# A change to a kernel

A Trainium2 kernel in raw Bass. Each change is traced through the code before it is run; then its result is given, and at the end why.

## The inputs

From the reference program:

~~~python
D_MODEL = 1024
BATCH = 1
SEQ = 512
DEPTH = 1
ROPE_THETA = 500000.0
EPS = 1e-6
Q_BLOCK = 128
NEG = -1e30
MLA_HEADS = 8
MLA_NOPE = 64
MLA_ROPE = 32
MLA_QK = MLA_NOPE + MLA_ROPE
MLA_V = 64
MLA_Q_LORA = 768
MLA_KV_LORA = 256
NSA_HEADS = 8
NSA_KV_GROUPS = 2
NSA_REP = NSA_HEADS // NSA_KV_GROUPS
NSA_HEAD = 64
NSA_ROT = NSA_HEAD // 4
CMP_LEN = 32
CMP_STRIDE = 16
CMP_HIDDEN = 256
SEL_LEN = 64
SEL_TOP = 8
SEL_Q_BLOCK = 64
WINDOW = 256
N_NSA_BRANCH = 3
FORCE_BONUS = 1e4
KV_W = NSA_KV_GROUPS * NSA_HEAD
N_BRANCH = 2
D_FF = -(-8 * D_MODEL // (3 * 256)) * 256
N_MOD = 6
IN_SIZES = (MLA_Q_LORA, MLA_KV_LORA, MLA_ROPE, NSA_HEADS * NSA_HEAD,
            KV_W, KV_W, KV_W, KV_W, KV_W, KV_W,
            NSA_HEADS * N_NSA_BRANCH, D_MODEL, D_MODEL)
D_IN = sum(IN_SIZES)
DEPTH_2 = 2
HEAD_DIM = 64
N_HEADS = D_MODEL // HEAD_DIM
N_HEADS_A = N_HEADS // 4
N_HEADS_B = N_HEADS // 4
N_HEADS_C = N_HEADS - N_HEADS_A - N_HEADS_B
WIDTH_A = N_HEADS_A * HEAD_DIM
def setup_inputs(seed=0):
    out = dict(first_inputs(seed))
    for name, value in second_inputs(seed + 1).items():
        if name != "x":
            out[name + "_2"] = value
    return out
def setup_inputs(seed=0):
    import zlib
    import numpy as np
    out = dict(_drawn_inputs(seed))
    spreads = {}
    factors = {'norm1_gain': 8.0,
     'mla_q_a_gain': 8.0,
     'mla_kv_a_gain': 8.0,
     'mla_q_gain': 8.0,
     'mla_k_gain': 8.0,
     'nsa_q_gain': 8.0,
     'nsa_kc_gain': 8.0,
     'nsa_ks_gain': 8.0,
     'nsa_kw_gain': 8.0,
     'cmp_pos_k': 8.0,
     'cmp_w1_k': 3.048,
     'cmp_w2_k': 3.172,
     'cmp_pos_v': 4.097,
     'norm2_gain': 7.092,
     'g_mix_2': 2.992,
     'lambda_k1_2': 4.108,
     'lambda_q2_2': 2.84,
     'g_diff_2': 42.848,
     'g_ffn_2': 7.945,
     'conv_b_2': 15.498,
     'g_final_2': 22.924}
    for name, (base, spread) in spreads.items():
        noise = np.random.default_rng([zlib.crc32(name.encode()), seed]).standard_normal(out[name].shape)
        drawn = base * np.exp(spread * noise) if base else spread * noise
        out[name] = __import__('jax').numpy.asarray(drawn.astype(out[name].dtype))
    for name, factor in factors.items():
        out[name] = (out[name] * factor).astype(out[name].dtype)
    return out
~~~

## The kernel

This version passes the check below. Parts that the changes do not touch are left out, as marked.

~~~python
import math
from contextlib import ExitStack
import numpy as np
import concourse.bass as bass
from concourse import mybir
D_MODEL, SEQ = 1024, 512
P = 128
KD = D_MODEL // P
TT = SEQ // P
LAYERS = 2
MLA_HEADS, MLA_NOPE, MLA_ROPE, MLA_V = 8, 64, 32, 64
MLA_QK = MLA_NOPE + MLA_ROPE
Q_LORA, KV_LORA = 768, 256
HEADS, GROUPS, HD = 8, 2, 64
REP = HEADS // GROUPS
ROT = HD // 4
# ... lines 17 to 20 left out
WINDOW = 256
# ... lines 22 to 25 left out
NEG = 1e30
N_MOD = 6
TAIL = 312
TAIL_VW, TAIL_G, TAIL_PE = 128, 256, 280
THETA = 500000.0
LAM_INIT = [0.8 - 0.6 * math.exp(-0.3 * layer) for layer in range(LAYERS)]
DIFF = 32
N_IN, N_TAIL, N_QB, N_KVB, N_GATE, N_OM, N_ON, N_WOUT = 8, 2, 3, 1, 8, 2, 2, 4
# ... lines 34 to 43 left out
        self.order = []
# ... lines 45 to 53 left out
        self.at = {p: j for j, p in enumerate(self.order)}
        total = len(self.order)
        self.slot = [j % RING for j in range(total - 4)] + [4, 5, 6, 7]
        self.before, held = [], {}
# ... lines 58 to 60 left out
        self.after = {before: j for j, before in enumerate(self.before) if before is not None}
# ... lines 62 to 64 left out
        for what, _ in self.order:
# ... lines 66 to 79 left out
        self.sums = 4 * HALVED + 4 * PAIRS * layer + 4 * inputs
# ... lines 81 to 87 left out
        self.first = (PLAIN + PAIRS) * layer
        self.split_parts = FB * (1 + layer)
        self.whole_hi = self.up + PLAIN - HALVED - 1 - layer - 10 * (1 + layer)
        self.parts = KD * 4 + 4 + (KD + 4) * layer
# ... lines 92 to 111 left out
        self.base = COUNTS[layer].up - N_IN2 - N_WOUT
# ... lines 113 to 118 left out
        self.sums = COUNTS[layer].sums - 4 * IN_HALVED
# ... lines 120 to 156 left out
def build(nc, xT_d, slabs_d, ada_d, c_d, cols_d, rows_d, consts_d, strips_d, pos_d, cpos_d,
          cmpw_d, cmpp_d, cmpw2_d, out_d):
    f32, f32r, i32 = mybir.dt.float32, mybir.dt.float32r, mybir.dt.int32
    ALU, ACT, AX = mybir.AluOpType, mybir.ActivationFunctionType, mybir.AxisListType
    ds = bass.ds
    ctx = ExitStack()
    with ctx:
        def sb(name, shape, dt=f32):
# ... lines 165 to 167 left out
        xT = sb("xT", [P, KD, SEQ])
# ... lines 169 to 174 stand in the diff
        consts = sb("consts", [P, NCONST])
        strip2 = sb("strip2", [P, SEQ])
# ... lines 177 to 181 left out
        small = sb("small", [P, 64])
# ... lines 183 to 188 left out
        def at(name, offset, shape, dt=f32):
            n = 4 * int(np.prod(shape[1:]))
            assert offset + n <= arena_size, (name, offset + n)
            return nc.alloc_sbuf_tensor_at(name, shape, dt, offset=arena_at + offset)
        z_tail = at("z_tail", 0, [P, TT, TAIL])
# ... lines 194 to 213 left out
        c_junk = at("c_junk", 106368, [P, HD])
# ... lines 215 to 226 stand in the diff
        cmpp = sb("cmpp", [P, 2, CMP_CHUNKS])
# ... lines 228 to 230 left out
        c_hi = at("c_hi", 37760, [P, KD, SEQ], f32r)
        c_lo = at("c_lo", 54144, [P, KD, SEQ], f32r)
# ... lines 233 to 242 left out
        O_mla = at("O_mla", 4992, [P, TT, MLA_HEADS * MLA_V])
# ... lines 244 to 247 left out
        OmT_hi = at("OmT_hi", 32768, [P, 4, SEQ], f32r)
        OmT_lo = at("OmT_lo", 40960, [P, 4, SEQ], f32r)
        g_hi = at("g_hi", 70528, [P, KD, SEQ], f32r)
        g_lo = at("g_lo", 86912, [P, KD, SEQ], f32r)
        OnT_hi = at("OnT_hi", 70528, [P, 4, SEQ], f32r)
        OnT_lo = at("OnT_lo", 78720, [P, 4, SEQ], f32r)
        mrg = at("mrg", 86912, [P, KD, SEQ])
        m_hi = at("m_hi", 0, [P, KD, SEQ], f32r)
        m_lo = at("m_lo", 16384, [P, KD, SEQ], f32r)
# ... lines 257 to 274 left out
        w_sums = [s_low[:, 0], s_low[:, 1]] + [aux[:, 1, 512 * i:512 * i + 512].rearrange("p (k f) -> p k f", k=4)
# ... lines 276 to 284 stand in the diff
        rope_2 = at("rope_2", 114688, [P, 4, 512])
# ... lines 286 to 291 left out
        O2 = at("O2", 100352, [P, TT, D_MODEL])
        lam_junk = at("lam_junk", 120832, [P, DIFF])
        diag = at("diag", 116736, [P, P])
# ... lines 295 to 301 stand in the diff
# ... lines 302 to 315 left out
        def row(name, i=0, n=None):
            a, m = ROWS[name]
# ... lines 318 to 324 stand in the diff
        lam_c = small[:, 2:3]
# ... lines 326 to 357 left out
        nsa_turned, nsa_act, nsa_dve = sem("nsa_turned"), sem("nsa_act"), sem("nsa_dve")
# ... lines 359 to 368 left out
        mla_turned, mla_act, mla_dve = sem("mla_turned"), sem("mla_act"), sem("mla_dve")
# ... lines 370 to 373 left out
        turned = sem("turned")
        turned_act, turned_dve = sem("turned_act"), sem("turned_dve")
        scores_ready, scores_masked, probs_ready = sem("scores_ready"), sem("scores_masked"), sem("probs_ready")
        probsT_ready, copied_act, copied_dve = sem("probsT_ready"), sem("copied_act"), sem("copied_dve")
        pv_done, out_used = sem("pv_done"), sem("out_used")
# ... lines 379 to 754 left out
        def meeting(name, eng, at_):
            def meet(n=1):
                for _ in range(n):
                    at_.meets += 1
                    eng.drain().then_inc(arrived[name], 1)
                    for other in ("pe", "act", "dve"):
                        eng.wait_ge(arrived[other], at_.meets)
# ... lines 762 to 765 left out
        S_BANKS, PT_BANKS, O_BANKS = 4, 2, 2
        M_SLOTS, P_SLOTS, PT_SLOTS, P_PAIRS = 2, 4, 3, 8
        FILL = (1, 1, 1, 1, 1)
        FILL_2 = ()
# ... lines 770 to 785 stand in the diff
                for t in tiles:
# ... lines 787 to 810 left out
                turn, at_step = 0, []
                for v, t in enumerate(self.values):
                    turn = max(turn, due[t])
                    if v >= PT_SLOTS + PT_BANKS:
                        turn = max(turn, at_step[v - PT_SLOTS - PT_BANKS] + 3)
                    at_step.append(turn)
                    self.turns.setdefault(turn, []).append(v)
                    self.pvs.setdefault(turn + 2, []).append(v)
                    self.takes.setdefault(turn + 3, []).append(v)
# ... lines 820 to 827 stand in the diff
            if slot < P_SLOTS:
# ... lines 829 to 832 left out
        def on_vector(jb, j):
            return j == TT - 1 and jb["vector"]
# ... lines 835 to 853 stand in the diff
                        O_mla[:, :, 64 * h:64 * h + 64], causal, turned_by=h + 1) for h in range(MLA_HEADS)]
        mla_turns = []
        for h in range(MLA_HEADS):
            mla_turns.append((lambda tt, h=h: q_m[:, tt, MLA_QK * h:MLA_QK * h + MLA_QK], mla_q[h]))
            mla_turns.append((lambda tt, h=h: kv_x[:, tt, h, 0:MLA_QK], mla_k[h]))
# ... lines 859 to 890 stand in the diff
                a, d = a + len(acts), d + len(dves)
                out.append((a, d))
            return out
        def nsa_sources(n):
# ... lines 895 to 925 stand in the diff
            meet = meeting("pe", pe, at_)
# ... lines 927 to 951 left out
            def part_waits(n=KD):
                base = at_.part
                at_.part += n
                return lambda k: pe.wait_ge(part_low, base + k + 1)
# ... lines 956 to 1057 left out
            def slab_features(slot, nk, n, hi_k, lo_k, bank_of, start, stop, ready=None, bank_ready=None,
                              order=None, banks_signal=False, after=None, first_signal=None):
                wh, wl = slab_view(w_hi, slot, nk, n), slab_view(w_lo, slot, nk, n)
                steps = ([(k, b) for b in order for k in range(nk)] if order
                         else [(k, b) for k in range(nk) for b in range(n // 128)])
                for k, b in steps:
                    if ready and b == 0:
                        ready(k)
                    if bank_ready and k == 0:
                        bank_ready(b)
                    bs = slice(128 * b, 128 * b + 128)
                    last = three(PS[:, bank_of(b), :], wh[:, k, bs], wl[:, k, bs], hi_k(k), lo_k(k),
                                 start and k == 0, stop and k == nk - 1)
                    if banks_signal and k == nk - 1 and b < n // 128 - 1:
                        last.then_inc(bank_done, 1)
                    if first_signal and k == nk - 1 and b == 0:
                        last.then_inc(first_signal, 1)
                    if after and k == nk - 1:
                        after(b)
                last.then_inc(slab_used, 1)
# ... lines 1078 to 1084 stand in the diff
                                  after=after if s == n - 1 else None)
                    at_.slab += 1
            def project_halves(t):
                base, par = at_.slab, at_.slab % 2
# ... lines 1089 to 1095 left out
                for s in range(N_DOWN):
                    pe.wait_ge(slab_split, base + s + 1)
# ... lines 1098 to 1295 left out
            def attend(jobs, ring, s_banks=S_BANKS, banks_ready=None, also=None, fill=FILL):
                plan = Plan(jobs)
                g0, v0, m0, p0 = at_.tile, at_.value, at_.map, at_.pair
                copies, a, d, joined = [], at_.acopies, at_.dcopies, []
                for m, j, _ in plan.values:
# ... lines 1301 to 1306 left out
                    at_.pair += is_pair(jobs[m])
# ... lines 1308 to 1336 stand in the diff
                    for v in plan.turns.get(step, ()):
                        m, j, i = plan.values[v]
                        lo, nb = key_range(jobs[m], j)
                        if is_pair(jobs[m]):
                            pe.wait_ge(combined, joined[v])
                        else:
                            pe.wait_ge(probs_ready, g0 + i + 1)
# ... lines 1344 to 1388 left out
            def nsa_turn(n, bank):
                src = nsa_sources(n)
# ... lines 1391 to 1397 left out
                    nsa_turn(n, n)
# ... lines 1399 to 1404 stand in the diff
                pe.wait_ge(nsa_dve, 3)
                nsa_turn(REP, 1)
            def compressed_scores():
                pe.wait_ge(ckk_ready, 1)
                pe.wait_ge(nsa_act, 6)
                pe.wait_ge(nsa_dve, 6)
# ... lines 1411 to 1541 left out
            def om_bank_ready(b):
                if b < 4:
# ... lines 1544 to 1553 stand in the diff
                if early is None:
# ... lines 1555 to 1562 left out
            for layer in range(LAYERS):
# ... lines 1564 to 1566 left out
                def two_turned(n):
                    pe.wait_ge(turned_act, a0 + counts[n - 1][0])
# ... lines 1569 to 1614 left out
                def o2_banks(b):
                    if b < 3:
                        pe.wait_ge(scores_masked, at_.tile)
                    elif b == 3:
                        pe.wait_ge(turned_dve, base + KD)
# ... lines 1620 to 1622 left out
                    else:
                        pe.wait_ge(out_used, m0 + len(two_jobs))
                def last_turn(b):
# ... lines 1626 to 1636 stand in the diff
            meet()
        @block.scalar
        def _(act):
# ... lines 1640 to 1860 left out
            A(stats[0:N_PAIR, 48:49], stats[0:N_PAIR, 48:49], ACT.Sqrt, scale=1.0 / HD, bias=eps_c[0:N_PAIR]
# ... lines 1862 to 1873 stand in the diff
            act.drain()
# ... lines 1875 to 1912 left out
            def take_kv(tt):
                if tt < TT - 1:
                    act.wait_ge(kv_done, tt + 1)
                else:
                    act.wait_ge(slab_used, at_.slab + N_KVB)
                src = PS[:, (4 + 2 * tt) % 8:(4 + 2 * tt) % 8 + 2, :].rearrange("p b f -> p (b f)").rearrange(
                    "p (h d) -> p h d", d=MLA_NOPE + MLA_V)
                A(kv_x[:, tt, :, 0:MLA_NOPE], src[:, :, 0:MLA_NOPE], ACT.Copy)
                A(kv_x[:, tt, :, MLA_QK:], src[:, :, MLA_NOPE:], ACT.Copy).then_inc(kv_taken, 1)
            act.wait_ge(c_summed, 1)
            q_squares(0)
# ... lines 1924 to 1930 stand in the diff
                if step in (1, 2):
# ... lines 1932 to 1941 left out
                if step - 1 in mla_step and mla_step[step - 1] % 2 == 0:
                    n = mla_step[step - 1]
                    act.wait_ge(mla_turned, n + 1)
                    A(mla_turns[n][1], PS[0:MLA_QK, 3, :], ACT.Copy, scale=q_gain[0:MLA_QK, :]).then_inc(mla_act, 1)
# ... lines 1946 to 2232 left out
        def _(dve):
# ... lines 2234 to 2395 left out
            def attend(jobs, ring, s_banks=S_BANKS, also=None, late=None):
# ... lines 2397 to 2399 left out
                for step in range(plan.steps):
                    if step < n:
# ... lines 2402 to 2406 left out
                        V.tensor_tensor_reduce(out=masked_slot(ring, plan.masks[step], 128 * nb),
# ... lines 2408 to 2410 left out
                                               accum_out=negmax[:, step % 8:step % 8 + 1]).then_inc(scores_masked, 1)
                    if step in plan.joins:
                        dve.wait_ge(probs_ready, g0 + plan.joins[step][1][2] + 1)
# ... lines 2414 to 2416 left out
                    for v in plan.turns.get(step, ()):
# ... lines 2418 to 2420 left out
                        _, nb = key_range(jobs[m], j)
# ... lines 2422 to 2424 left out
                        V.tensor_copy(turned_slot(ring, v, 128 * nb),
# ... lines 2426 to 2434 stand in the diff
                at_.value += len(plan.values)
                at_.map += len(jobs)
            def join(ring, plan, jobs, tiles):
# ... lines 2438 to 2444 left out
                for _, j, i in tiles:
                    _, nb = key_range(jobs[m], j)
                    a, b = (probs_slot(ring, plan.slots[i - 1 + c], 128 * nb) for c in (0, 1))
# ... lines 2448 to 2459 stand in the diff
                    dve.drain().then_inc(out_used, 1)
                else:
                    for tt in range(TT):
                        V.scalar_tensor_tensor(out=jb["out"][:, tt, :], in0=o[:, tt, :], scalar=inv[:, tt:tt + 1],
                                               in1=jb["out"][:, tt, :], op0=ALU.mult, op1=ALU.add)
                    dve.drain().then_inc(out_used, 1)
# ... lines 2466 to 2519 left out
# ... lines 2520 to 2530 stand in the diff
# ... lines 2531 to 2591 left out
                V.tensor_scalar(c_kb[0:N_PAIR, HD * g:HD * g + HD], cr, group_mask[0:N_PAIR, g:g + 1], None, ALU.mult)
# ... lines 2593 to 2601 stand in the diff
            cm = const("cmask").rearrange("p (t n) -> p t n", t=TT).unsqueeze(2).to_broadcast([P, TT, GROUPS, N_CMP])
# ... lines 2603 to 2608 left out
            mn, sums = stats[:, 64:96], stats[:, 96:128]
# ... lines 2610 to 2923 left out
            for layer in range(LAYERS):
# ... lines 2925 to 2977 left out
                for n in range(IN_HALVED):
# ... lines 2979 to 2995 left out
                    take(n, "M7", 1, 1).then_inc(c22_taken, 1)
# ... lines 2997 to 3011 stand in the diff
                at_.turn_a += counts[-1][0]
# ... lines 3013 to 3021 left out
                def o2_low(n, i):
                    dve.wait_ge(turned_act, at_.turn_a + n + 1)
                    V.tensor_tensor(o2_splits[i][2], PS[:, 3, :], o2_splits[i][1].bitcast(f32), ALU.subtract
                                    ).then_inc(turned_dve, 1)
# ... lines 3026 to 3079 left out
    first = np.concatenate([qn, kc, vc, ks, vs, cq, ckv], 1)
# ... lines 3081 to 3122 left out
    window = np.where((dist >= 0) & (dist < WINDOW), 0.0, NEG)
# ... lines 3124 to 3131 left out
    parts = {"ident": np.eye(P), "mean": np.full((P, P), 1.0 / D_MODEL),
             "freq": np.broadcast_to(freq, (P, N_FREQ)), "rowvalid": token >= ends[0],
             "cmask": np.where(ends <= token[:, :, None], 0.0, NEG).reshape(P, -1),
             "causal": np.where(dist >= 0, 0.0, NEG)}
    return np.concatenate([np.asarray(parts[n], np.float32) for n in CONSTS], 1)
~~~

## The check

Each version is built for the chip and then run in the instruction-level simulator with its race detector on. The run must end, and the outputs must be finite and agree with the reference within bounds. A version can fail by a data race, a semaphore race, a deadlock, NaN or inf, wrong values, a read of memory that it has not written, or a refusal by the build. The simulator fills memory that was never written with NaN and refuses most reads of bytes that still belong to an earlier tile. The race detector takes semaphore waits and drains, with what follows from them, as order. Queue order serves between TensorE's matmuls and transposes, except in the row-tile case below; on another engine it does not order a compute instruction's write after an earlier compute instruction's read, whatever the distance. It also counts as data races, when nothing orders them, two engines on one PSUM bank and 32-partition quadrant, reads included; two matmuls from different row tiles of one tiling mode into one bank and quadrant; and two Pool instructions in which different Q7 cores both read or both write the same 16 partitions, the cores being counted from each operand's start partition. A wait on an engine's compute instruction covers its earlier compute instructions. Most reads of SBUF or PSUM bytes last written under another tensor's name are refused, padding included.

## Change 1, to the kernel above

~~~diff
--- before.py
+++ after.py
@@ -169,6 +169,7 @@
         raw = sb("raw", [P, 2, SLAB])
         w_hi = sb("w_hi", [P, 2, SLAB], f32r)
         w_lo = sb("w_lo", [P, 2, SLAB], f32r)
+        aux_at = -(-nc.sbuf_base // 32) * 32
         aux = sb("aux", [P, 2, D_MODEL])
         cols = sb("cols", [P, NCOL])
         rows = sb("rows", [P, NROW])
@@ -215,12 +216,14 @@
         c_rope = at("c_rope", 106624, [P, 4, ROT // 2])
         l_sq = at("l_sq", 101248, [P, 512])
         kw_sq = at("kw_sq", 103296, [P, TT * GROUPS * HD])
-        kw_rope = at("kw_rope", 105344, [P, 4, TT * GROUPS * ROT // 2])
+        kw_rope = at("kw_rope", 95104, [P, 4, TT * GROUPS * ROT // 2])
         c_p = at("c_p", 4992, [P, REP * TT, 64])
         c_sm = at("c_sm", 9088, [P, REP * TT, 64])
         qT_n = at("qT_n", 72576, [P, HEADS, SEQ])
         qT_u = at("qT_u", 88960, [P, REP, SEQ])
-        kT_n = at("kT_n", 97152, [P, 2, SEQ])
+        qT_split = at("qT_split", 72576, [P, HEADS, SEQ], f32r)
+        kT_hi = at("kT_hi", 97152, [P, 2, SEQ], f32r)
+        kT_lo = [at("ksT_lo", 105344, [P, SEQ], f32r), at("kwT_lo", 95104, [P, SEQ], f32r)]
         O_nsa = at("O_nsa", 107392, [P, TT, HEADS * HD])
         ring_n = at("ring_n", 54144, [P, 9, SEQ])
         cmpw2 = sb("cmpw2", [P, 2, 2, HD])
@@ -276,9 +279,10 @@
                                                for i in (0, 1)]
         z2 = at("z2", 32768, [P, 6, TT, 512])
         t4 = at("t4", 81920, [P, KD + 1, SEQ])
-        T2 = at("T2", 0, [P, 16, SEQ])
-        T2a = at("T2a", 57344, [P, 8, SEQ])
-        T2b = aux[:].rearrange("p a (b s) -> p (a b) s", s=SEQ)
+        z2_split = at("z2_split", 32768, [P, 6, TT, 512], f32r)
+        T2 = at("T2", 0, [P, 16, SEQ], f32r)
+        T2a = at("T2a", 57344, [P, 4, SEQ], f32r)
+        T2b = nc.alloc_sbuf_tensor_at("T2b", [P, 4, SEQ], f32r, offset=aux_at)
         ring_2 = at("ring_2", 81920, [P, 9, SEQ])
         ring_x = at("ring_x", 32768, [P, 4, SEQ])
         ring_y = at("ring_y", 116736, [P, 3, SEQ])
@@ -295,7 +299,8 @@
         tok = stats[:, 248:252]
         ratio = stats[:, 252:256]
         sq_2 = at("sq_2", 116736, [P, TT * 4 * HD])
-        o_hi = at("o_hi", 57344, [P, KD, SEQ], f32r)
+        o_hi_far = at("o_hi_far", 57344, [P, 4, SEQ], f32r)
+        o_hi_near = at("o_hi_near", 0, [P, 4, SEQ], f32r)
         o_lo = at("o_lo", 24576, [P, KD, SEQ], f32r)
         PS = ctx.enter_context(nc.psum_tensor("PS", [P, 8, 512], f32))
         crow_ps = PS[:, 6:8, :].rearrange("p a f -> p (a f)")
@@ -318,7 +323,6 @@
             return rows[:, a + i:a + i + (n or m)]
         ident, mean_w = const("ident"), const("mean")
         causal = const("causal")
-        halves, quarters = small[:, 32:34], small[:, 34:38]
         q_gain, q_cols, group_mask = small[:, 40:41], small[:, 42:44], small[:, 44:46]
         eps_c = small[:, 0:1]
         norm1_b = small[:, 48:56]
@@ -770,16 +774,34 @@
         class Plan:
             def __init__(self, jobs):
                 self.scores, self.values, self.sums = [], [], []
+                self.together, self.home, self.prior, self.finishes = {}, [None] * len(jobs), {}, {}
                 for m, jb in enumerate(jobs):
                     self.sums.append([sum(len(x["q"]) for x in jobs[:m]) + c for c in range(len(jb["q"]))])
-                tiles, m = [], 0
+                tiles, m, mates, last_in = [], 0, 0, {}
                 while m < len(jobs):
-                    group = [m + 1, m] if m + 1 < len(jobs) and is_pair(jobs[m + 1]) else [m]
+                    woven = m + 1 < len(jobs) and is_pair(jobs[m + 1])
+                    group = [m + 1, m] if woven else [m, m + 1] if jobs[m]["mate"] else [m]
+                    for i, g in enumerate(group):
+                        if jobs[m]["mate"]:
+                            self.home[g] = (6 + mates % O_BANKS, TT * HD * i)
+                        else:
+                            self.home[g] = (6 + g % O_BANKS, 0)
+                        self.prior[g] = last_in.get(self.home[g][0], 0)
+                        self.finishes[g] = () if jobs[g]["mate"] else (g - 1, g) if jobs[m]["mate"] else (g,)
+                    for g in group:
+                        last_in[self.home[g][0]] = g + 1
+                    mates += jobs[m]["mate"]
                     for j in (3, 0, 2, 1):
+                        at0 = len(self.scores)
                         for g in group:
                             for c in range(len(jobs[g]["q"])):
-                                self.scores.append((g, c, j, len(group) > 1))
+                                self.scores.append((g, c, j, woven))
                             tiles.append((g, j, len(self.scores) - 1))
+                        if jobs[m]["mate"] or woven:
+                            self.together[at0] = (at0, at0 + 1)
+                        for i in range(at0, len(self.scores)):
+                            if i not in (at0, at0 + 1) or at0 not in self.together:
+                                self.together[i] = (i,)
                     m += len(group)
                 paired = [t for t in tiles if is_pair(jobs[t[0]])]
                 due, self.joins = {}, {}
@@ -820,8 +842,8 @@
                 self.steps = turn + 4
         def is_pair(jb):
             return len(jb["q"]) == 2
-        def query_tile(q, j):
-            return q[:, j, :] if len(q.shape) == 3 else q[:, 128 * j:128 * j + 128]
+        def key_tiles(k, rows, lo, nb):
+            return k[rows, lo:lo + nb, :] if len(k.shape) == 3 else k[rows, 128 * lo:128 * (lo + nb)]
         def masked_slot(ring, slot, n):
             return ring[0][:, slot, 0:n] if slot < M_SLOTS else ring[2][:, 0, 0:n]
         def probs_slot(ring, slot, n):
@@ -835,19 +857,23 @@
         def key_range(job, j):
             lo = max(0, j - 2) if job["window"] else 0
             return lo, j - lo + 1
-        def job(q, k, v, out, strip=None, window=False, coef=None, mode="set", turned_by=None, vector=True):
-            return dict(vector=vector, q=q if isinstance(q, tuple) else (q,), k=k, v=v, out=out, strip=strip, window=window, coef=coef, mode=mode, turned_by=turned_by)
+        def job(q, k, v, out, strip=None, window=False, coef=None, mode="set", turned_by=None, vector=True, rows=None,
+                mate=False):
+            return dict(rows=rows, mate=mate, vector=vector, q=q if isinstance(q, tuple) else (q,), k=k, v=v, out=out, strip=strip, window=window, coef=coef, mode=mode, turned_by=turned_by)
         def sigm(h, b):
             return z_tail[:, :, TAIL_G + 3 * h + b]
         nsa_jobs = []
         for r in range(REP):
-            for g in range(GROUPS):
-                h = g * REP + r
-                for b, kslot, v in ((1, 0, lambda kb, g=g: z[:, 1, kb, 384 + 64 * g:448 + 64 * g]),
-                                    (2, 1, lambda kb, g=g: z_tail[:, kb, TAIL_VW + 64 * g:TAIL_VW + 64 + 64 * g])):
-                    nsa_jobs.append(job(qT_n[:, 2 * r + g, :], kT_n[:, kslot, :], v,
+            for b in (1, 2):
+                for g in range(GROUPS):
+                    h = g * REP + r
+                    v = ((lambda kb, g=g: z_tail[:, kb, TAIL_VW + 64 * g:TAIL_VW + 64 + 64 * g]) if b == 2
+                         else (lambda kb, g=g: z[:, 1, kb, 384 + 64 * g:448 + 64 * g]))
+                    nsa_jobs.append(job(((qT_split[:, 2 * r, :], qT_split[:, 2 * r + 1, :]),),
+                                        (kT_hi[:, b - 1, :], kT_lo[b - 1][:]), v,
                                         O_nsa[:, :, 64 * h:64 * h + 64], strip2[:] if b == 2 else causal,
-                                        window=b == 2, coef=sigm(h, b), mode="add"))
+                                        window=b == 2, coef=sigm(h, b), mode="add",
+                                        rows=(slice(64 * g, 64 * g + 64),), mate=g == 0))
         mla_q = [qT_far[0:MLA_QK, h, :] if h < 2 else qT_n[0:MLA_QK, h - 2, :] for h in range(MLA_HEADS)]
         mla_k = [kT_near[0:MLA_QK, h, :] if h < 4 else kT_far[0:MLA_QK, h - 4, :] for h in range(MLA_HEADS)]
         mla_jobs = [job(mla_q[h], mla_k[h], lambda kb, h=h: kv_x[:, kb, h, MLA_QK:],
@@ -859,32 +885,40 @@
         MLA_STEP0, MLA_STEPS = 30, 3
         ADA_STEPS = [35 + 4 * k for k in range(KD)]
         mla_step = {MLA_STEP0 + MLA_STEPS * n: n for n in range(2 * MLA_HEADS)}
-        plain_q = [z2[:, 1, :, 256:384], z2[:, 2, :, 0:128], z2[:, 1, :, 384:512], z2[:, 2, :, 128:256]]
-        diff_q = [T2[:, i, :] for i in (0, 1, 2, 3, 8, 9, 10, 11)]
-        dilated_q = [T2[:, (12 if h % 2 == 0 else 4) + h // 2, :] for h in range(8)]
+        plain_q = [(z2_split[:, 1, :, 256 + 128 * i:384 + 128 * i], z2_split[:, 2, :, 128 * i:128 * i + 128])
+                   for i in (0, 1)]
+        diff_q = [(T2[:, 2 * i, :], T2[:, 2 * i + 1, :]) for i in (0, 1)]
+        dilated_q = [(T2[:, 12 + i, :], T2[:, 4 + i, :]) for i in range(4)]
+        plain_k = [(T2b[:, i, :], T2[:, 8 + i, :]) for i in (0, 1)]
+        diff_k = [(T2b[:, 2 + i, :], T2[:, 10 + i, :]) for i in (0, 1)]
+        dilated_k = [(T2a[:, i, :], z2_split[:, 4, :, 128 * i:128 * i + 128]) for i in range(4)]
         two_jobs = []
+        def half_rows(h):
+            return slice(64 * (h % 2), 64 * (h % 2) + 64)
         for h in range(4):
-            two_jobs.append(job(plain_q[h], T2b[:, h // 2, :],
-                                lambda kb, h=h: z2[:, 2, kb, 256 + 64 * h:320 + 64 * h],
-                                O2[:, :, 512 + 64 * h:576 + 64 * h], causal, vector=False))
-            two_jobs.append(job((diff_q[2 * h], diff_q[2 * h + 1]), T2b[:, 2 + h // 2, :],
+            other = h + 1 - 2 * (h % 2)
+            two_jobs.append(job((plain_q[other // 2],), plain_k[other // 2],
+                                lambda kb, h=other: z2[:, 2, kb, 256 + 64 * h:320 + 64 * h],
+                                O2[:, :, 512 + 64 * other:576 + 64 * other], causal, vector=False,
+                                rows=(half_rows(other),)))
+            two_jobs.append(job((diff_q[h // 2], diff_q[h // 2]), diff_k[h // 2],
                                 lambda kb, h=h: z2[:, 1, kb, 64 * h:64 * h + 64],
-                                O2[:, :, 768 + 64 * h:832 + 64 * h], causal, vector=False))
+                                O2[:, :, 768 + 64 * h:832 + 64 * h], causal, vector=False,
+                                rows=tuple(slice(64 * (h % 2) + DIFF * c, 64 * (h % 2) + DIFF * c + DIFF)
+                                           for c in (0, 1))))
         for h in range(8):
-            two_jobs.append(job(dilated_q[h], T2a[:, h // 2, :],
+            two_jobs.append(job((dilated_q[h // 2],), dilated_k[h // 2],
                                 lambda kb, h=h: z2[:, 5, kb, 64 * h:64 * h + 64],
-                                O2[:, :, 64 * h:64 * h + 64], strip2[:]))
+                                O2[:, :, 64 * h:64 * h + 64], strip2[:], rows=(half_rows(h),), mate=h % 2 == 0))
         DILATED_AT = 48
         DIFF_SQ, DIFF_SUM, DIFF_ROOT, DIFF_SCALE = 58, 60, 62, 64
         O2_TURNS = [(56, 4, 3), (59, 5, 7), (63, 0, 10), (67, 6, 8), (70, 7, 8), (73, 1, 12), (80, 2, 14)]
         o2_step = {step: n for n, (step, _, _) in enumerate(O2_TURNS)}
-        def whole(n, src, w, dst, scale):
-            return (src, w, [(dst, scale)], []) if n % 2 == 0 else (src, w, [], [(dst, scale)])
-        def apart(n, src, slots, masks):
-            parts = [(slots[i], masks[:, i:i + 1]) for i in range(masks.shape[1])]
-            return (src, P, parts, []) if n % 2 == 0 else (src, P, [], parts)
+        def split_turn(src, homes, scale):
+            hi, lo = homes
+            return (src, P, [(hi, scale)], [(lo, hi, scale)])
         def laid(bank, dst):
-            return bank.rearrange("p (t d) -> p t d", t=TT) if len(dst.shape) == 3 else bank
+            return bank.rearrange("p (t d) -> p t d", t=TT) if len(dst.shape) == 3 and len(bank.shape) == 2 else bank
         def turned_counts(items):
             out, a, d = [], 0, 0
             for _, _, acts, dves in items:
@@ -895,31 +929,34 @@
             if n < REP:
                 return lambda tt: z[:, 0, tt, 128 * n:128 * n + 128]
             return (lambda tt: z[:, 1, tt, 256:384]) if n == REP else (lambda tt: z_tail[:, tt, 0:128])
-        def nsa_parts(n):
+        def nsa_split(n):
             if n < REP:
-                return [(qT_u[:, n, :], -HD ** -0.5)] + [(qT_n[:, 2 * n + g, :], halves[:, g:g + 1])
-                                                        for g in range(GROUPS)]
-            return [(kT_n[:, n - REP, :], 1.0)]
+                return qT_split[:, 2 * n, :], qT_split[:, 2 * n + 1, :], -HD ** -0.5
+            return kT_hi[:, n - REP, :], kT_lo[n - REP][:], 1.0
+        NSA_HIGH = {0: 2, 1: 3, 2: 5, 3: 6, REP: 7, REP + 1: 8}
         def two_src(chunk, at0):
             return lambda tt: z2[:, chunk, tt, at0:at0 + 128]
-        two_turns = [whole(i, two_src(2, 128 * i), P, T2b[:, i, :], 1.0) for i in range(2)]
-        two_turns += [whole(i, two_src(0, 256 + 128 * i), P, T2b[:, 2 + i, :], 1.0) for i in range(2)]
-        two_turns += [apart(i, two_src(1, 256 + 128 * i), plain_q[2 * i:2 * i + 2], halves) for i in range(2)]
-        two_turns += [apart(i, two_src(0, 128 * i), diff_q[4 * i:4 * i + 4], quarters) for i in range(2)]
-        two_turns += [apart(i, two_src(3, 128 * i), dilated_q[2 * i:2 * i + 2], halves) for i in range(4)]
-        two_turns += [whole(i, two_src(4, 128 * i), P, T2a[:, i, :], 1.0) for i in range(4)]
+        two_turns = [split_turn(two_src(2, 128 * i), plain_k[i], 1.0) for i in range(2)]
+        two_turns += [split_turn(two_src(0, 256 + 128 * i), diff_k[i], 1.0) for i in range(2)]
+        two_turns += [split_turn(two_src(1, 256 + 128 * i), plain_q[i], -HD ** -0.5) for i in range(2)]
+        two_turns += [split_turn(two_src(0, 128 * i), diff_q[i], -DIFF ** -0.5) for i in range(2)]
+        two_turns += [split_turn(two_src(3, 128 * i), dilated_q[i], -HD ** -0.5) for i in range(4)]
+        two_turns += [split_turn(two_src(4, 128 * i), dilated_k[i], 1.0) for i in range(4)]
         two_turn_chunk = [2] * 2 + [0] * 2 + [1] * 2 + [0] * 2 + [3] * 4 + [4] * 4
         HEAD = 8
         turn_step = {step: HEAD + n for n, step in enumerate((3, 8, 13, 18, 23, 28, 33, 38))}
+        def tiles_of(t):
+            return lambda i: t[:, i, :]
+        def o_high(i):
+            return o_hi_far[:, i, :] if i < 4 else o_hi_near[:, i - 4, :]
         def turn_split(src, hi, lo, n, gains=None):
-            return [(lambda tt, i=i: src(tt, i), hi[:, i, :], lo[:, i, :], gains[i] if gains else None)
-                    for i in range(n)]
+            return [(lambda tt, i=i: src(tt, i), hi(i), lo(i), gains[i] if gains else None) for i in range(n)]
         c_splits = turn_split(lambda tt, i: z[:, 2, tt, 128 * i:128 * i + 128] if i < 4
-                              else z[:, 3, tt, 128 * (i - 4):128 * (i - 4) + 128], c_hi, c_lo, 8,
+                              else z[:, 3, tt, 128 * (i - 4):128 * (i - 4) + 128], tiles_of(c_hi), tiles_of(c_lo), 8,
                               [col("q_a", i) for i in range(6)] + [col("kv_a", i) for i in range(2)])
-        om_splits = turn_split(lambda tt, i: O_mla[:, tt, 128 * i:128 * i + 128], OmT_hi, OmT_lo, 4)
-        on_splits = turn_split(lambda tt, i: O_nsa[:, tt, 128 * i:128 * i + 128], OnT_hi, OnT_lo, 4)
-        o2_splits = turn_split(lambda tt, i: O2[:, tt, 128 * i:128 * i + 128], o_hi, o_lo, 8)
+        om_splits = turn_split(lambda tt, i: O_mla[:, tt, 128 * i:128 * i + 128], tiles_of(OmT_hi), tiles_of(OmT_lo), 4)
+        on_splits = turn_split(lambda tt, i: O_nsa[:, tt, 128 * i:128 * i + 128], tiles_of(OnT_hi), tiles_of(OnT_lo), 4)
+        o2_splits = turn_split(lambda tt, i: O2[:, tt, 128 * i:128 * i + 128], o_high, tiles_of(o_lo), 8)
         @block.tensor
         def _(pe):
             at_ = Place()
@@ -1078,7 +1115,7 @@
             def project(hi, lo, n, ready, bank_ready=None, after=None, by_bank=1, first=0):
                 for s in range(first, n):
                     pe.wait_ge(slab_split, at_.slab + 1)
-                    slab_features(at_.slab % 2, 2, 1024, lambda k: hi[:, 2 * s + k, :], lambda k: lo[:, 2 * s + k, :],
+                    slab_features(at_.slab % 2, 2, 1024, lambda k: hi(2 * s + k), lambda k: lo(2 * s + k),
                                   lambda b: b, s == 0, s == n - 1, ready=lambda k: ready(2 * s + k),
                                   bank_ready=bank_ready if s == 0 else None, banks_signal=s == n - 1,
                                   order=range(KD) if s == n - 1 or s < by_bank - 1 else None,
@@ -1308,29 +1345,44 @@
                     joined.append(at_.pair)
                 n = len(plan.scores)
                 for step in range(plan.steps):
-                    if step < n:
+                    for i in plan.together.get(step, ()):
+                        m = plan.scores[i][0]
+                        if banks_ready:
+                            banks_ready(i)
+                        if jobs[m]["turned_by"] and i % TT == 0:
+                            pe.wait_ge(mla_act, jobs[m]["turned_by"])
+                            pe.wait_ge(mla_dve, jobs[m]["turned_by"])
+                        if i >= s_banks:
+                            pe.wait_ge(scores_masked, g0 + i - s_banks + 1)
+                    if step in plan.together and jobs[plan.scores[step][0]]["rows"] is None:
                         m, c, j, _ = plan.scores[step]
                         lo, nb = key_range(jobs[m], j)
-                        if banks_ready:
-                            banks_ready(step)
-                        if jobs[m]["turned_by"] and step % TT == 0:
-                            pe.wait_ge(mla_act, jobs[m]["turned_by"])
-                            pe.wait_ge(mla_dve, jobs[m]["turned_by"])
-                        if step >= s_banks:
-                            pe.wait_ge(scores_masked, g0 + step - s_banks + 1)
-                        nc.tensor.matmul(PS[:, step % s_banks, 0:128 * nb], query_tile(jobs[m]["q"][c], j),
+                        nc.tensor.matmul(PS[:, step % s_banks, 0:128 * nb], jobs[m]["q"][c][:, 128 * j:128 * j + 128],
                                          jobs[m]["k"][:, 128 * lo:128 * (lo + nb)], start=True, stop=True
                                          ).then_inc(scores_ready, 1)
+                    elif step in plan.together:
+                        for part, (of_q, of_k) in enumerate(((0, 0), (0, 1), (1, 0))):
+                            for i in plan.together[step]:
+                                m, c, j, _ = plan.scores[i]
+                                lo, nb = key_range(jobs[m], j)
+                                rows_, wide = jobs[m]["rows"][c], max(2, nb)
+                                last = nc.tensor.matmul(PS[:, i % s_banks, 0:128 * wide],
+                                                        key_tiles(jobs[m]["q"][c][of_q], rows_, j, 1),
+                                                        key_tiles(jobs[m]["k"][of_k], rows_, lo, wide),
+                                                        start=part == 0, stop=part == 2)
+                                if part == 2:
+                                    last.then_inc(scores_ready, 1)
                     if TURN_LAG <= step < TURN_LAG + len(fill):
                         release_clock(fill[step - TURN_LAG])
                     for v in plan.pvs.get(step - 1, ()):
                         m, j, _ = plan.values[v]
                         lo, nb = key_range(jobs[m], j)
                         pe.wait_ge(*copies[v])
-                        if v in plan.first and m >= O_BANKS:
-                            pe.wait_ge(out_used, m0 + m - O_BANKS + 1)
+                        if v in plan.first and plan.prior[m]:
+                            pe.wait_ge(out_used, m0 + plan.prior[m])
+                        bank, col0 = plan.home[m]
                         for b in range(nb):
-                            last = nc.tensor.matmul(PS[:, 6 + m % O_BANKS, 64 * j:64 * j + 64],
+                            last = nc.tensor.matmul(PS[:, bank, col0 + 64 * j:col0 + 64 * j + 64],
                                                     turned_slot(ring, v, 512)[:, 128 * b:128 * b + 128],
                                                     jobs[m]["v"](lo + b), start=b == 0, stop=b == nb - 1)
                         last.then_inc(pv_done, 1)
@@ -1399,6 +1451,7 @@
             def keys_turn():
                 pe.wait_ge(ck_ready, 1)
                 pe.wait_ge(nsa_act, 3)
+                pe.wait_ge(nsa_dve, 1)
                 nc.tensor.transpose(PS[:, 0, 0:N_PAIR], c_kb[0:N_PAIR, :], ident[0:N_PAIR, 0:N_PAIR]
                                     ).then_inc(ck_turned, 1)
                 pe.wait_ge(ks_ready, 1)
@@ -1544,10 +1597,10 @@
                     pe.wait_ge(turned_dve, on_turned - 3 + b)
                 else:
                     pe.wait_ge(banks_drained, at_.drain - (1 if b < 6 else 0))
-            project(OmT_hi, OmT_lo, N_OM, lambda k: None, om_bank_ready)
-            project(OnT_hi, OnT_lo, N_ON, lambda k: None,
+            project(tiles_of(OmT_hi), tiles_of(OmT_lo), N_OM, lambda k: None, om_bank_ready)
+            project(tiles_of(OnT_hi), tiles_of(OnT_lo), N_ON, lambda k: None,
                     lambda b: pe.wait_ge(bank_free, at_.free + b + 1))
-            project(m_hi, m_lo, N_WOUT, part_waits(),
+            project(tiles_of(m_hi), tiles_of(m_lo), N_WOUT, part_waits(),
                     lambda b: pe.wait_ge(bank_free, at_.free + 8 + b + 1), mean_of_first(t3), by_bank=2)
             at_.free += 16
             def mlp(t, mean=False, early=None):
@@ -1626,11 +1679,11 @@
                     if b == 2:
                         o2_transpose(KD - 1)
                 pe.wait_ge(slab_split, at_.slab + 1)
-                slab_features(at_.slab % 2, 2, 1024, lambda k: o_hi[:, k, :], lambda k: o_lo[:, k, :],
+                slab_features(at_.slab % 2, 2, 1024, o_high, tiles_of(o_lo),
                               lambda b: b, True, False, ready=lambda k: pe.wait_ge(turned_dve, base + order.index(k) + 1),
                               bank_ready=o2_banks, order=(0, 1, 2, 4, 5, 6, 7, 3), after=last_turn)
                 at_.slab += 1
-                project(o_hi, o_lo, N_WOUT, lambda k: pe.wait_ge(turned_dve, base + order.index(k) + 1),
+                project(o_high, tiles_of(o_lo), N_WOUT, lambda k: pe.wait_ge(turned_dve, base + order.index(k) + 1),
                         None, first=1)
                 mlp(t4 if layer < LAYERS - 1 else t3, layer == LAYERS - 1, layer)
             norm(t3, warm=0)
@@ -1862,12 +1915,17 @@
               ).then_inc(ck_root, 1)
             for tt in range(TT):
                 latent_squares(0, z[:, 2, tt, :], tt)
-            for n in (0, 2):
+            def nsa_high(n, bank):
                 act.wait_ge(nsa_turned, n + 1)
-                for dst, scale in nsa_parts(n):
-                    A(dst, PS[:, n, :], ACT.Copy, scale=scale).then_inc(nsa_act, 1)
+                hi, _, scale = nsa_split(n)
+                A(hi, PS[:, bank, :], ACT.Copy, scale=scale).then_inc(nsa_act, 1)
+            for n in range(REP):
+                nsa_high(n, n)
+                if n % 2 == 0:
+                    A(qT_u[:, n, :], PS[:, n, :], ACT.Copy, scale=-HD ** -0.5).then_inc(nsa_act, 1)
             act.wait_ge(ck_turned, 1)
             A(c_kkT[:], PS[:, 0, 0:N_PAIR], ACT.Copy).then_inc(ckk_ready, 1)
+            nsa_high(REP, 1)
             act.wait_ge(c_shifted, 1)
             A(c_p[:, :, 0:N_PAIR], c_sm[:, :, 0:N_PAIR], ACT.Exp, scale=-1.0).then_inc(c_probs, 1)
             take(3, 4, 8)
@@ -1924,7 +1982,9 @@
             take_kv(0)
             act.wait_ge(q_taken_dve, 2)
             q_squares(1)
-            for tt in (1, 2, 3):
+            take_kv(1)
+            nsa_high(REP + 1, 3)
+            for tt in (2, 3):
                 take_kv(tt)
             act.drain()
             def mla_also(step):
@@ -2426,9 +2486,9 @@
                                       PS[:, S_BANKS + v % PT_BANKS, 0:128 * nb]).then_inc(copied_dve, 1)
                     for v in plan.takes.get(step, ()):
                         if v in plan.last:
-                            m = plan.values[v][0]
                             dve.wait_ge(pv_done, v0 + v + 1)
-                            finish(jobs[m], m, plan.sums[m][0] % 8)
+                            for m in plan.finishes[plan.values[v][0]]:
+                                finish(jobs[m], m, plan.sums[m][0] % 8, plan.home[m])
                     if late:
                         late(step)
                 at_.tile += n
@@ -2448,12 +2508,12 @@
                     by = r[:, 1:2] if j > 1 else r[:, 0:1]
                     V.scalar_tensor_tensor(out=b, in0=b, scalar=by, in1=a, op0=ALU.mult, op1=ALU.add
                                            ).then_inc(combined, 1)
-            def finish(jb, m, of):
+            def finish(jb, m, of, home):
                 inv = stats[:, 216 + 4 * (m % 2):220 + 4 * (m % 2)]
                 then(V.reciprocal(inv, rowsum[:, of, :]))
                 if jb["coef"] is not None:
                     then(V.tensor_tensor(inv, inv, jb["coef"], ALU.mult))
-                o = PS[:, 6 + m % O_BANKS, 0:TT * HD].rearrange("p (t d) -> p t d", t=TT)
+                o = PS[:, home[0], home[1]:home[1] + TT * HD].rearrange("p (t d) -> p t d", t=TT)
                 by = inv.unsqueeze(2).to_broadcast([P, TT, HD])
                 if jb["mode"] == "set":
                     V.tensor_tensor(jb["out"], o, by, ALU.mult)
@@ -2520,11 +2580,7 @@
             at_.roots += 1
             at_.part += KD
             dve.wait_ge(rest_loaded, 16 * 9)
-            V.tensor_reduce(halves, ident.rearrange("p (a b) -> p a b", b=HD), axis=AX.X, op=ALU.add)
-            V.tensor_reduce(quarters, ident.rearrange("p (a b) -> p a b", b=DIFF), axis=AX.X, op=ALU.add)
             dve.drain()
-            V.tensor_scalar(halves, halves, -HD ** -0.5, None, ALU.mult)
-            V.tensor_scalar(quarters, quarters, -DIFF ** -0.5, None, ALU.mult)
             V.memset(c_vb[:], 0.0)
             for g in range(GROUPS):
                 V.tensor_reduce(group_mask[:, g:g + 1], ident[:, N_CMP * g:N_CMP * g + N_CMP], axis=AX.X, op=ALU.add)
@@ -2593,9 +2649,15 @@
             dve.drain().then_inc(ck_ready, 1)
             def take_turned(n, bank):
                 dve.wait_ge(nsa_turned, n + 1)
-                for dst, scale in nsa_parts(n):
-                    V.tensor_scalar(dst, PS[:, bank, :], scale, None, ALU.mult).then_inc(nsa_dve, 1)
+                dve.wait_ge(nsa_act, NSA_HIGH[n])
+                hi, lo, scale = nsa_split(n)
+                V.scalar_tensor_tensor(out=lo, in0=PS[:, bank, :], scalar=scale, in1=hi.bitcast(f32), op0=ALU.mult,
+                                       op1=ALU.subtract).then_inc(nsa_dve, 1)
+                if n in (1, 3):
+                    V.tensor_scalar(qT_u[:, n, :], PS[:, bank, :], -HD ** -0.5, None, ALU.mult).then_inc(nsa_dve, 1)
+            take_turned(0, 0)
             take_turned(1, 1)
+            take_turned(2, 2)
             take_turned(3, 3)
             take_turned(REP, 1)
             dve.wait_ge(c_scored, 1)
@@ -2997,15 +3059,14 @@
                     take(n, "M7", 1, 0).then_inc(c21_taken, 1)
                     dve.drain().then_inc(banks_drained, 1)
                 rope(IN_HALVED)
-                counts = turned_counts(two_turns)
-                turn0 = at_.turn
+                counts, act0 = turned_counts(two_turns), at_.turn_a
                 def two_taken(n):
                     _, _, _, dves = two_turns[n]
-                    if dves:
-                        dve.wait_ge(turned, turn0 + n + 1)
-                    for dst, scale in dves:
-                        V.tensor_scalar(dst, laid(PS[:, n % 4 if n < HEAD else 3, :], dst), scale, None, ALU.mult
-                                        ).then_inc(turned_dve, 1)
+                    dve.wait_ge(turned_act, act0 + counts[n][0])
+                    for dst, hi, scale in dves:
+                        V.scalar_tensor_tensor(out=dst, in0=laid(PS[:, n % 4 if n < HEAD else 3, :], dst), scalar=scale,
+                                               in1=laid(hi.bitcast(f32), dst), op0=ALU.mult, op1=ALU.subtract
+                                               ).then_inc(turned_dve, 1)
                 for n in range(HEAD):
                     two_taken(n)
                 at_.turn += len(two_turns)
~~~

### Trace

1. Hunks in order.
- `aux_at`: offset recorded before `aux`.
- Layout: `kw_rope` to 95104; `qT_split`, `kT_hi`, `kT_lo`; `z2_split`; T2/T2a/T2b become f32r; `o_hi` becomes far/near. `halves`, `quarters` go.
- `Plan`: `together`, `home`, `prior`, `finishes`.
- Jobs: `rows`, `mate`, (hi, lo) operands; NSA job order.
- Turn tables, `turn_split`, `project` take functions.
- PE: three matmuls per score on row tiles; PV bank from `home`; new wait `nsa_dve` 1.
- ACT `nsa_high`; DVE `take_turned`, `two_taken`, `finish`.

2. Aliases in the NSA arena. `qT_split` is 72576 + 16384 = 88960, exactly the old `qT_n` span. `kT_hi` is 97152 to 101248, ending where `l_sq` starts. `ksT_lo` is 105344 to 107392, ending at `O_nsa`; it covers `c_junk` (106368) and `c_rope` (106624), whose users are left out, but their names tie them to the compressed key, finished at `ck_ready` before `take_turned(REP, 1)`. `kwT_lo` and `kw_rope` at 95104 cover `qT_u[:, 3]` (88960 + 6144 = 95104). Can they overwrite it while compressed scores read it? DVE passes `dve.wait_ge(c_scored, 1)` right after the REP turn; the kw lines are left out, and nothing printed places them earlier.

3. NSA turn counts. ACT: n=0 gives 1, `qT_u` 2; n=1 gives 3; n=2 gives 4, 5; n=3 gives 6; REP 7; REP+1 8. `NSA_HIGH` = 2, 3, 5, 6, 7, 8 matches, and waiting for 2 and 5 rather than 1 and 4 keeps ACT's second read of that bank apart from DVE's. DVE: 1; 2, 3; 4; 5, 6; 7; 8. PE reuses bank 0 after `nsa_act` 3 and the new `nsa_dve` 1, so both readers are finished. Bank 1 is reused after `nsa_dve` 3, which is `qT_u[:, 1]`. `compressed_scores` waits 6 and 6, covering all four `qT_u`. Any wait for `nsa_dve` 7 or 8 also implies the high part, since DVE waits for ACT first.

4. Does `nsa_high(REP, 1)` block ACT for ever? PE issues that turn in `keys_turn`, before `compressed_scores`, and ACT's next wait, `c_shifted`, needs those scores anyway. PE needs `nsa_dve` 3, which needs only ACT 3. No cycle. `nsa_high(REP + 1, 3)` stands between `take_kv(1)` and `take_kv(2)`; kv tiles use banks (4+2tt)%8, so tile 3 uses banks 2 and 3 and is the only one meeting bank 3. The PE lines placing that turn are left out; no printed line puts it after tile 3.

5. `Plan.together`. NSA: scores 0 and 1 are jobs 0 and 1 at j=3, so `together[0]=(0,1)` and step 1 has no entry. A woven group has three scores: (0,1), then (2,). MLA has one score per j, so each gets its own entry; the odd `at0 not in self.together` test could skip a second lone score, but no such group exists. All 64 NSA scores are issued: last `together[62]=(62,63)`.

6. Score banks and row tiles. Scores i and i+1 go to `i % s_banks` and its successor, different banks for 3 or 4. Rows 0-63 and 64-127 (or 32-row slices at 0/32/64/96, starts the Trainium skill's TensorE page permits) never meet in one bank without `scores_masked`: with three banks, at step 4, i=5 waits `g0+3`, covering score 2, last user of bank 2. Within one score the three parts use the same rows, start on part 0, stop on part 2. With nb=1, `wide`=2 reads keys 0-255, which exist; the extra columns land in the same bank and masking reads only `128 * nb`.

7. Does waiting one tile ahead deadlock? With three banks PE at step s needs tiles to s-2 masked, so DVE has finished step s-3. Its takes there need PV at PE step s-3 (`pvs` at turn+2, issued at step turn+3; take at turn+3) and turns at PE step s-3, all already issued. No cycle.

8. PV banks. Mates share bank 6 or 7, columns 0-255 and 256-511. The skill's PSUM page says a start clears written-bits over the whole bank, not data. Each PV chain b=0..nb-1 is issued without another start in between, so no open group is cleared. `finish` runs for both after the second mate's last value, so DVE does not read while PE still writes that bank. `prior`: jobs 4, 5 wait 2 (jobs 0, 1); in the two-branch list jobs 8, 9 wait 7, the job-6 bank; 10, 11 wait 8; 12, 13 wait 10; 14, 15 wait 12. Old job 8 also waited 7. `out_used` still counts one per job, so `O2_TURNS` (10 for jobs 8, 9; 12 for 10, 11) holds. `inv` alternates by m%2 and each finish drains.

9. MLA turns overwrite `qT_n` during NSA? MLA head h writes slot h-2 at about step 30+6h: h=2, step 42, slot 0 (r=0 ends at step 16); h=4, step 54, slot 2 (r=1 ends at 32); h=6, step 66, slot 4 (r=2 ends at 48). The ACT wait on `mla_turned` covers PE's earlier scores.

10. Two-branch buffers. Plain q high overwrites its own source (chunk 1) and low overwrites chunk 2 columns 0-255, sources of turns 0 and 1. T2a spans 57344 to 65536, exactly z2 chunk 3, whose turns 8-11 precede T2a's 12-15. Dilated low overwrites its own chunk-4 source. T2 slots 0-3, 4-7, 8-9, 10-11, 12-15 are disjoint. Each source is consumed by a transpose ACT waits for, and DVE waits `act0 + counts[n][0]`, so hi exists before it is subtracted. `laid` reshapes a flat hi only for dilated k; a 3D hi passes unchanged. All reads use the writing names. T2b's 8192 bytes equal `aux`, if `sb` rounds to 32 as `aux_at` does; that body is left out.

11. Output split. `o_hi_near` at 0-8192 is T2[0..3], read only before step 48; first written about step 56. `o_hi_far[i]` replaces T2a[i]: i=0 at step 63 (readers 48-55), i=1 at 73 (56-63), i=2 at 80 (64-71), i=3 after the scores. `o_lo[0]` replaces T2[12], read in 48-55. The second mate's scores are issued early, never later, so these margins stand. What else uses bytes 0-8192 during the projection is left out.

12. Removed code: `halves` and `quarters` served only the deleted `apart` and `nsa_parts`; all printed `project` calls pass functions. DVE's dropped `turned` wait follows from ACT's.

13. Position of `two_taken` against ACT's take of the same turn within an attention step is left out; a cycle there cannot be read.

14. No fault is established. The riskiest new access is `kw_rope`/`kwT_lo` over `qT_u[:, 3]`, which `dve.wait_ge(c_scored, 1)` closes if the kw lines follow it; then the shared PV bank, closed by `prior` and `finishes`. A pass is forecast, with remaining doubt in the omitted interleaving.

Verdict before the run: it passes the check (chance of passing: 79 in 100).

### Result

The version passed the check. It also gave the right result on a Trainium2 chip.

## Why change 1 passed

A near version failed with a data race:

~~~text
RaceCondition: Single-core race (core 0)
WRITE(o_hi_160) without proper synchronization with prior op READ(z2_split_134) which is PE instruction #5965, but this WRITE is only synchronized with PE instructions through #5962.
Prior Instruction I-8670 :  PE Matmult out=[dt.float32@PS_set+512:[[4096, 128], [1, 256]]] in=[dt.float32r@z2_split_134_set+8320:[[12288, 64], [512, 2], [1, 128]], dt.float32r@T2_135_set+6656:[[8192, 64], [1, 128]]] start_tensor_calc=False stop_tensor_calc=False tile_size=(64, 128) tile_position=(0, 0) 
[cut]
~~~

From that version to this one (the hunks that bear on the fault; 2 others are left out):

~~~diff
--- before.py
+++ after.py
@@ -300,5 +300,6 @@
         ratio = stats[:, 252:256]
         sq_2 = at("sq_2", 116736, [P, TT * 4 * HD])
-        o_hi = at("o_hi", 57344, [P, KD, SEQ], f32r)
+        o_hi_far = at("o_hi_far", 57344, [P, 4, SEQ], f32r)
+        o_hi_near = at("o_hi_near", 0, [P, 4, SEQ], f32r)
         o_lo = at("o_lo", 24576, [P, KD, SEQ], f32r)
         PS = ctx.enter_context(nc.psum_tensor("PS", [P, 8, 512], f32))
@@ -945,13 +946,16 @@
         HEAD = 8
         turn_step = {step: HEAD + n for n, step in enumerate((3, 8, 13, 18, 23, 28, 33, 38))}
+        def tiles_of(t):
+            return lambda i: t[:, i, :]
+        def o_high(i):
+            return o_hi_far[:, i, :] if i < 4 else o_hi_near[:, i - 4, :]
         def turn_split(src, hi, lo, n, gains=None):
-            return [(lambda tt, i=i: src(tt, i), hi[:, i, :], lo[:, i, :], gains[i] if gains else None)
-                    for i in range(n)]
+            return [(lambda tt, i=i: src(tt, i), hi(i), lo(i), gains[i] if gains else None) for i in range(n)]
         c_splits = turn_split(lambda tt, i: z[:, 2, tt, 128 * i:128 * i + 128] if i < 4
-                              else z[:, 3, tt, 128 * (i - 4):128 * (i - 4) + 128], c_hi, c_lo, 8,
+                              else z[:, 3, tt, 128 * (i - 4):128 * (i - 4) + 128], tiles_of(c_hi), tiles_of(c_lo), 8,
                               [col("q_a", i) for i in range(6)] + [col("kv_a", i) for i in range(2)])
-        om_splits = turn_split(lambda tt, i: O_mla[:, tt, 128 * i:128 * i + 128], OmT_hi, OmT_lo, 4)
-        on_splits = turn_split(lambda tt, i: O_nsa[:, tt, 128 * i:128 * i + 128], OnT_hi, OnT_lo, 4)
-        o2_splits = turn_split(lambda tt, i: O2[:, tt, 128 * i:128 * i + 128], o_hi, o_lo, 8)
+        om_splits = turn_split(lambda tt, i: O_mla[:, tt, 128 * i:128 * i + 128], tiles_of(OmT_hi), tiles_of(OmT_lo), 4)
+        on_splits = turn_split(lambda tt, i: O_nsa[:, tt, 128 * i:128 * i + 128], tiles_of(OnT_hi), tiles_of(OnT_lo), 4)
+        o2_splits = turn_split(lambda tt, i: O2[:, tt, 128 * i:128 * i + 128], o_high, tiles_of(o_lo), 8)
         @block.tensor
         def _(pe):
@@ -1676,9 +1680,9 @@
                         o2_transpose(KD - 1)
                 pe.wait_ge(slab_split, at_.slab + 1)
-                slab_features(at_.slab % 2, 2, 1024, lambda k: o_hi[:, k, :], lambda k: o_lo[:, k, :],
+                slab_features(at_.slab % 2, 2, 1024, o_high, tiles_of(o_lo),
                               lambda b: b, True, False, ready=lambda k: pe.wait_ge(turned_dve, base + order.index(k) + 1),
                               bank_ready=o2_banks, order=(0, 1, 2, 4, 5, 6, 7, 3), after=last_turn)
                 at_.slab += 1
-                project(o_hi, o_lo, N_WOUT, lambda k: pe.wait_ge(turned_dve, base + order.index(k) + 1),
+                project(o_high, tiles_of(o_lo), N_WOUT, lambda k: pe.wait_ge(turned_dve, base + order.index(k) + 1),
                         None, first=1)
                 mlp(t4 if layer < LAYERS - 1 else t3, layer == LAYERS - 1, layer)
~~~

The place most easily broken is the home of the transposed output's high half. `o2_splits` for i=4 starts at step 56 (`O2_TURNS` entry `(56, 4, 3)`), while dilated scores run to the end.

`dilated_k` keeps its low half in `z2_split[:, 4, ...]`, bytes 65536 to 73728. In the near version `o_hi = at("o_hi", 57344, [P, KD, SEQ], f32r)` ended at 73728, so tiles 4 to 7 lay on chunk 4. Each 2048-byte tile holds one token tile of all four key pairs.

The message fits. `z2_split` offset 8320 is 8192+128: chunk 4, pair 1, token tiles 0 and 1. `T2` offset 6656 is slot 13, query tile 0. That is score 58, the high-query by low-key part. The unordered write is likely tile 4 or 5; the message gives no offset.

Now `o_hi_near` lies at 0 to 8192, on `T2[0..3]`, the diff query halves. The first 48 scores are the last to read them. `o_hi_far[i]` replaces `T2a[i]`, at steps 63, 73 and 80 for i=0 to 2, after that pair's scores (48-55, 56-63, 64-71); i=3 follows the loop.

The rule, from the code's layout and the message: a write needs order after every read of those bytes.

The trace in hindsight. Step 11 decided it: `o_hi_near` "is T2[0..3], read only before step 48; first written about step 56". Recounted, four woven groups of 12 scores give 48, and `o_hi_far` matches its pairs. 

Step 14 names `kw_rope` over `qT_u[:, 3]` as riskiest; the near run broke at `o_hi`, which step 11 had closed. Step 11 did not treat `o_lo[4..7]`, bytes 32768 to 40960, where `ring_x` also lies.

Steps 2, 4, 10, 11 and 13 leaned on left-out lines: the kw code, PE's placement of the last keys turn, the `sb` rounding, other users of bytes 0 to 8192, and `two_taken`'s place. Step 8's reading of `out_used` rests on a finish order partly left out. The pass settles these for the simulator; the chip run separately gave the right result.

To carry over. When a change gives an operand a second half in a formerly dead source region, list every later tensor laid over those bytes, and compare the step of its first write with the last step that reads the new half.
